# A change to a kernel

A Trainium2 kernel in Tile for eight cores. Each change is traced through the code before it is run; then its result is given, and at the end why.

## The inputs

From the reference program:

~~~python
D_MODEL = 2048
BATCH = 1
SEQ = 512
DEPTH = 1
CHUNK = 64
Q_BLOCK = 128
SB_HEAD_DIM = 64
SB_WIDTH = D_MODEL // 2
SB_HEADS = SB_WIDTH // SB_HEAD_DIM
CONV_GROUP_DIM = 64
CONV_WIDTH = D_MODEL // 4
CONV_GROUPS = CONV_WIDTH // CONV_GROUP_DIM
CONV_KERNEL = 31
SG_HEAD_DIM = 128
SG_WIDTH = D_MODEL // 4
SG_HEADS = SG_WIDTH // SG_HEAD_DIM
SG_CHUNK = 128
D_MIX = SB_WIDTH + CONV_WIDTH + SG_WIDTH
D_IN_PROJ = 3 * SB_WIDTH + 2 * CONV_WIDTH + 2 * SG_WIDTH
D_FF = ((8 * D_MODEL // 3 + 255) // 256) * 256
FFN_CONV_KERNEL = 3
EPS = 1e-6
kernel_name = 'hybrid_sb_conformer_sgmlp_block'
_first_inputs = setup_float32
_narrow_inputs = setup_float32
~~~

The reference program's inputs, by name, type and shape, before any split over the cores:

~~~text
x: bfloat16 [1, 512, 2048]
mix_norm: bfloat16 [1, 2048]
w_in: bfloat16 [1, 2048, 5120]
conv_w: bfloat16 [1, 31, 512]
conv_b: bfloat16 [1, 512]
conv_ln_g: bfloat16 [1, 512]
conv_ln_b: bfloat16 [1, 512]
sg_v_norm: bfloat16 [1, 512]
sg_w: bfloat16 [1, 4, 128, 128]
sg_b: bfloat16 [1, 4, 128]
merge_norm: bfloat16 [1, 2048]
w_out: bfloat16 [1, 2048, 2048]
ffn_norm: bfloat16 [1, 2048]
w_gate: bfloat16 [1, 2048, 5632]
w_up: bfloat16 [1, 2048, 5632]
ffn_conv_w: bfloat16 [1, 3, 5632]
ffn_conv_b: bfloat16 [1, 5632]
w_down: bfloat16 [1, 5632, 2048]
final_norm: bfloat16 [2048]
~~~

## The kernel

This version passes the check below. Parts that the changes do not touch are left out, as marked.

~~~python
from concourse import mybir
import concourse.bass as bass
from contextlib import ExitStack
BF = mybir.dt.bfloat16
F32 = mybir.dt.float32
F32R = mybir.dt.float32r
ACT = mybir.ActivationFunctionType
ALU = mybir.AluOpType
AX = mybir.AxisListType
ET = mybir.EngineType
EPS = 1e-6
KT = 16
CH = 256
PAD = 16
def input_shard_spec():
    a = ("core_a", "core_b", "hbm")
    return {
        "w_gate": (None, None, a),
        "w_up": (None, None, a),
        "w_down": (None, a, None),
        "w_out": (None, None, a),
        "ffn_norm": (None, a),
        "ffn_conv_w": (None, None, a),
        "ffn_conv_b": (None, a),
        "conv_w": (None, None, a),
        "conv_b": (None, a),
        "conv_ln_g": (None, a),
        "conv_ln_b": (None, a),
    }
class Merge:
    LAT = 0.17
    def __init__(self, banks=8):
        self.free = {}
        self.events = {}
        self.chains = []
        self.banks = banks
    def add(self, prio, gen):
        self.chains.append([prio, len(self.chains), gen, 0.0, None, None, None])
    def _advance(self, c):
        while True:
            try:
                step = c[2].send(c[6])
            except StopIteration:
                return False
            c[6] = None
            if step[0] == "set":
                self.events[step[1]] = c[3]
# ... lines 48 to 51 left out
            elif step[0] == "free":
                self.banks += step[1]
            else:
                c[4] = step
                return True
    def run(self):
        live = [c for c in self.chains if self._advance(c)]
        while live:
            cand = []
            for c in list(live):
                alive = True
                while alive and c[4][0] == "ev" and all(e in self.events for e in c[4][1:]):
                    c[3] = max([c[3]] + [self.events[e] for e in c[4][1:]])
                    alive = self._advance(c)
# ... lines 66 to 70 left out
                    continue
                if step[0] == "X":
                    ts = [max(c[3] + self.LAT, self.free.get(e, 0.0)) for e in "AD"]
                    k = 0 if ts[0] + step[1] <= ts[1] + step[2] else 1
                    cand.append((ts[k], c[0], c[1], c, "AD"[k], step[1 + k]))
                    continue
                if len(step) > 2 and step[2] > self.banks - (c[0] >= 10) * (step[2] > 0):
                    continue
                same = c[5] == "P" and step[0] == "P"
                t = max(c[3] if same else c[3] + self.LAT, self.free.get(step[0], 0.0))
                cand.append((t, c[0], c[1], c, step[0], step[1]))
            if not live:
                break
            assert cand, [(c[0], c[4]) for c in live]
            best = min(cand, key=lambda e: e[:3])
            limit = best[0] + 0.6 * best[5]
            best = min((e for e in cand if e[4] == best[4] and e[0] <= limit), key=lambda e: (e[1], e[0], e[2]))
            t, c, eng, dur = best[0], best[3], best[4], best[5]
            step = c[4]
            c[3] = t + dur
            self.free[eng] = c[3]
            c[5] = eng
            if step[0] == "X":
                c[6] = eng
            elif len(step) > 2:
                self.banks -= step[2]
            if not self._advance(c):
                live.remove(c)
def kernel(tc, ins, outs):
    nc = tc.nc
    out = outs[0]
    V, S, T, G, SY = nc.vector, nc.scalar, nc.tensor, nc.gpsimd, nc.sync
# ... lines 103 to 107 left out
    with tc.sbuf_pool(name="cst", bufs=1) as cp, tc.sbuf_pool(name="wts", bufs=1) as wp, \
            tc.sbuf_pool(name="act", bufs=1) as ap, tc.sbuf_pool(name="tmp", bufs=2) as tp, \
            tc.psum_pool(name="ps", bufs=8) as pp, ExitStack() as late:
        stg = ExitStack()
        sa = stg.enter_context(tc.sbuf_pool(name="sa", bufs=1))
        late.enter_context(tc.manual_schedule(engines={ET.PE, ET.Activation, ET.DVE, ET.Pool, ET.SP}))
        def ps(name, dt=F32, n=512):
            return pp.tile([128, n], dt, name=name, tag="ps")
        x_in, w_in = ins["x"], ins["w_in"]
        xr = [sa.tile([128, 2048], BF, name=f"xrow{t}") for t in range(2)]
        xrow = xr * 2
        stg0 = sa.tile([16, 128], BF, name="stg0")
        stg1 = sa.tile([36, 64], BF, name="stg1")
        stg2 = sa.tile([4, 128], BF, name="stg2")
        stg3 = sa.tile([24, 128], BF, name="stg3")
        gv = cp.tile([128, 128], BF, name="gv")
        sgb = cp.tile([128, 128], BF, name="sgb")
        sgw = sa.tile([128, 128], BF, name="sgw")
        fg8 = sa.tile([8, 256], BF, name="fg8")
# ... lines 127 to 129 left out
        def ld(out_, in_):
            SY.dma_start(out=out_, in_=in_)
        def ld_x(t):
            ld(xrow[t][:], x_in[0, 128 * t:128 * t + 128, :])
        def new_w(name):
            return sa.tile([128, KT, 128], BF, name=name)
        def ld_w(w, o, c, n):
            ld(w[:, :, o:o + n], w_in[0, :, bass.ds(c, n)].rearrange("(k p) c -> p k c", p=128))
# ... lines 138 to 155 left out
        ld_w(w_u, 0, head * 128 + 4096, 128)
        ld(gv[:], ins["sg_v_norm"][0:1, bass.ds(head * 128, 128)].to_broadcast([128, 128]))
        ld(sgb[:], ins["sg_b"][0, bass.ds(head, 1), :].to_broadcast([128, 128]))
        ld_w(w_v, 0, head * 128 + 4608, 128)
        recent = []
        def bulk(out_, in_):
            d = SY.dma_start(out=out_, in_=in_)
            if len(recent) >= 3:
                tc.add_manual_dep(d.ins, recent[-3].ins.name,
                                  mybir.DependencyInfo(mybir.DependencyClass.Sync, mybir.DependencyReason.DATA),
                                  reason="bound the bulk loads in flight")
            recent.append(d)
        xo = ap.tile([128, 4, 256], BF, name="xo")
        wo_a = wp.tile([128, 8, 256], BF, name="wo_a")
        wo_b = wp.tile([128, 4, 256], BF, name="wo_b")
        wo_c = wp.tile([128, 4, 256], BF, name="wo_c")
        wo = ins["w_out"]
        wg = [wp.tile([128, KT, n], BF, name=f"wg{i}") for i, n in enumerate((384, 320))]
        wu = [wp.tile([128, KT, n], BF, name=f"wu{i}") for i, n in enumerate((384, 320))]
        def loads():
            yield ("ev", "xp01", "xp11", "sq0", "sq1")
            ld_x(2)
# ... lines 178 to 189 left out
            for i, (c0, n) in enumerate(((0, 384), (384, 320))):
                for w, nm in ((wg, "w_gate"), (wu, "w_up")):
                    for q in range(4):
                        bulk(w[i][:, 4 * q:4 * q + 4, :],
                             ins[nm][0, 512 * q:512 * q + 512, c0:c0 + n].rearrange("(k p) c -> p k c", p=128))
            yield ("set", "loads")
        ident = cp.tile([128, 128], BF, name="ident")
        G.memset(ident[:], 1.0)
        G.affine_select(out=ident[:], in_=ident[:], pattern=[[-1, 128]], compare_op=ALU.is_equal, fill=0.0, base=0, channel_multiplier=1)
        identf = cp.tile([128, 128], F32, name="identf")
        neg = cp.tile([128, 128], BF, name="neg")
        G.memset(neg[:], 0.0)
        G.affine_select(out=neg[:], in_=neg[:], pattern=[[1, 128]], compare_op=ALU.is_gt, fill=-1e38, base=0, channel_multiplier=-1)
        trif = sa.tile([128, 128], F32, name="trif")
        G.memset(trif[:], -1.0)
        G.affine_select(out=trif[:], in_=trif[:], pattern=[[-1, 128]], compare_op=ALU.is_ge, fill=0.0, base=0, channel_multiplier=1)
        tri = cp.tile([128, 128], F32R, name="tri")
        negonef = sa.tile([128, 128], F32, name="negonef")
        G.memset(negonef[:], -1.0)
        negone = cp.tile([128, 128], F32R, name="negone")
        onesf = cp.tile([128, 128], F32, name="onesf")
        G.memset(onesf[:], 1.0)
        ones = cp.tile([128, 128], BF, name="ones")
        G.memset(ones[:], 1.0)
        j128 = cp.tile([128, 128], BF, name="j128")
        G.memset(j128[:], 1.0 / 128)
        bm = cp.tile([128, 128], BF, name="bm")
        G.memset(bm[:], 0.0)
        G.memset(bm[0:64, 0:64], 1.0 / 64)
        G.memset(bm[64:128, 64:128], 1.0 / 64)
        cbm = sa.tile([128, 128], F32, name="cbm")
        cmat = cp.tile([128, 64], F32, name="cmat")
        m8 = cp.tile([128, 128], F32, name="m8")
        G.memset(m8[:], 1.0)
        G.affine_select(out=m8[:], in_=m8[:], pattern=[[-8, 16], [0, 8]], compare_op=ALU.is_ge, fill=0.0, base=0, channel_multiplier=1)
        G.affine_select(out=m8[:], in_=m8[:], pattern=[[8, 16], [0, 8]], compare_op=ALU.is_ge, fill=0.0, base=7, channel_multiplier=-1)
        epsc = cp.tile([128, 1], F32, name="epsc")
        G.memset(epsc[:], EPS)
        zeroc = cp.tile([128, 1], F32, name="zeroc")
        G.memset(zeroc[:], 0.0)
        sel8 = cp.tile([8, 128], BF, name="sel8")
        G.memset(sel8[:], 1.0)
        G.affine_select(out=sel8[:], in_=sel8[:], pattern=[[0, 16], [1, 8]], compare_op=ALU.is_equal, fill=0.0, base=0, channel_multiplier=-1)
        gT = cp.tile([128, 16], F32, name="gT")
        cc_ = cp.tile([128, 28], F32, name="cc_")
        rsc = [cp.tile([128, 2], F32, name=f"rsc{c}") for c in range(2)]
        rsu = [ap.tile([128, 128], F32, name=f"rsu{c}") for c in range(2)]
        sq4 = cp.tile([128, 8], F32, name="sq4")
        rsel = [cp.tile([128, 1], F32, name=f"rsel{c}") for c in range(2)]
        rsb = [ap.tile([128, CH], F32, name=f"rsb{c}") for c in range(2)]
        dC0 = ap.tile([128, 8, 516], BF, name="dC0")
        cv_ = cp.tile([128, 36], F32, name="cv_")
        coef = cp.tile([128, 32], F32, name="coef")
        toep = cp.tile([128, 32, 64], BF, name="toep")
        bcen = cp.tile([128, 1], F32, name="bcen")
        sgwT = cp.tile([128, 128], BF, name="sgwT")
        fg = cp.tile([128, 256], F32, name="fg")
        hT = [sa.tile([128, KT, CH], BF, name=f"hT{c}") for c in range(2)]
        qT = [ap.tile([128, CH], BF, name=f"qT{c}") for c in range(2)]
        kT = [ap.tile([128, CH], BF, name=f"kT{c}") for c in range(2)]
        vv = [ap.tile([128, 2, 128], BF, name=f"vv{c}") for c in range(2)]
        ht = ap.tile([128, PAD + 256], BF, name="ht")
        G.memset(ht[:, 0:PAD], 0.0)
        pS = [ap.tile([128, CH], BF, name=f"pS{c}") for c in range(2)]
        pG = [ap.tile([128, 128], BF, name=f"pG{c}") for c in range(2)]
        pB = [ap.tile([64, CH], BF, name=f"pB{c}") for c in range(2)]
        dS = [ap.tile([128, 8, CH], BF, name=f"dS{c}") for c in range(2)]
        dG = [ap.tile([128, 8, 128], BF, name=f"dG{c}") for c in range(2)]
        dB = [ap.tile([128, 4, CH], BF, name=f"dB{c}") for c in range(2)]
        halo = [ap.tile([128, 6, 2], F32, name=f"halo{c}") for c in range(3)]
        G.memset(halo[0][:], 0.0)
        cstack = [None]
        cc = None
        sems = []
        def open_cc(n, dests):
            nonlocal cc, sems
            if cstack[0] is not None:
                cstack[0].close()
            cstack[0] = ExitStack()
            cc = cstack[0].enter_context(tc.collective(replica_groups=groups, sems=n, shared_outs=dests))
            sems = list(cc.sems)
        def send(out_, src, **kw):
            s = sems.pop(0)
            inc = cc.remote_dma_broadcast_einops(out_, src, remote_sem=s, **kw)
            cc.wait_inc(s, inc, acquire=[out_])
        def rsqrt_(out_, in_, tmp, scale=1.0):
            S.activation(tmp, in_, ACT.Ln, bias=epsc[0:in_.shape[0]], scale=scale)
            S.activation(out_, tmp, ACT.Exp, scale=-0.5)
        def cpy(e, out_, in_, scale=None):
            if e == "A":
                S.activation(out_, in_, ACT.Copy, scale=1.0 if scale is None else scale)
            elif scale is None:
                V.tensor_copy(out_, in_)
            else:
                V.tensor_scalar(out_, in_, scale, None, ALU.mult)
        def mf(n):
            return n / 1950.0
        def mm(n):
            return n / 2400.0
        def col(r):
            return cc_[:, r:r + 1]
        def prep():
            yield ("at", 3.9)
            yield ("P", 0.1, 1)
            p = ps("gps", BF, 1024)
            T.transpose(p[:, 0:16], stg0[:], ident[0:16, 0:16])
            yield ("D", 0.1)
            V.tensor_copy(gT[:], p[:, 0:16])
            yield ("free", 1)
            yield ("set", "gT")
            yield ("D", 0.5)
            V.tensor_copy(identf[:], ident[:])
            V.tensor_tensor(cbm[:], identf[:], bm[:], ALU.subtract)
            V.tensor_tensor(cmat[:], cbm[:, 0:64], cbm[:, 64:128], ALU.add)
            V.memset(coef[:], 0.0)
            yield ("D", 0.3)
            V.tensor_copy(tri[:], trif[:])
            V.tensor_copy(negone[:], negonef[:])
            yield ("at", 10.2)
            yield ("P", 0.2, 1)
            p = ps("vps", BF, 1024)
            T.transpose(p[0:64, 0:NR], stg1[0:NR, :], ident[0:NR, 0:NR])
            T.transpose(p[64:128, 0:NR], stg1[0:NR, :], ident[0:NR, 0:NR])
            yield ("D", 0.5)
            V.tensor_copy(cv_[:, 0:NR], p[:, 0:NR])
            V.tensor_copy(coef[0:64, 0:31], cv_[0:64, r_cw + 30:r_cw - 1:-1])
            V.tensor_copy(coef[64:128, 1:32], cv_[64:128, r_cw + 30:r_cw - 1:-1])
            yield ("free", 1)
            yield ("P", 0.2, 1)
            p2 = ps("bps")
            T.matmul(p2[:, 0:1], lhsT=cbm[:], rhs=cv_[:, r_cb:r_cb + 1], start=True, stop=True)
            yield ("D", 1.1)
            V.tensor_copy(bcen[:], p2[:, 0:1])
            V.tensor_tensor(toep[:, 0:16, :], cmat[:].unsqueeze(1).to_broadcast([128, 16, 64]),
                            coef[:, 0:16].unsqueeze(2).to_broadcast([128, 16, 64]), ALU.mult)
            yield ("free", 1)
            yield ("D", 1.1)
            V.tensor_tensor(toep[:, 16:32, :], cmat[:].unsqueeze(1).to_broadcast([128, 16, 64]),
                            coef[:, 16:32].unsqueeze(2).to_broadcast([128, 16, 64]), ALU.mult)
            yield ("set", "toep")
            yield ("at", 17.0)
            yield ("P", 0.2, 1)
            p3 = ps("wps", BF, 1024)
            T.transpose(p3[:, 0:128], sgw[:], ident[:])
            yield ("D", 0.3)
            V.tensor_copy(sgwT[:], p3[:, 0:128])
            V.memset(sgwT[64:128, 0:64], 0.0)
            yield ("free", 1)
            yield ("set", "sgwT")
            yield ("P", 0.2, 1)
            p4 = ps("cps", BF, 1024)
            T.transpose(p4[:, 0:4], stg2[:], ident[0:4, 0:4])
            yield ("D", 0.1)
            V.tensor_copy(cc_[:, 0:4], p4[:, 0:4])
            yield ("free", 1)
            yield ("set", "cc")
            yield ("ev", "loads")
            yield ("at", 30.0)
            yield ("P", 0.2, 1)
            p4 = ps("cps", BF, 1024)
            T.transpose(p4[:, 0:24], stg3[:], ident[0:24, 0:24])
            yield ("P", 0.2, 1)
            p5 = ps("fgps")
            T.matmul(p5[:, 0:256], lhsT=sel8[:], rhs=fg8[:], start=True, stop=True)
            yield ("D", 0.1)
            V.tensor_copy(cc_[:, 4:28], p4[:, 0:24])
            yield ("free", 1)
            yield ("set", "cf")
            yield ("D", 0.35)
            V.tensor_copy(fg[:], p5[:, 0:256])
            yield ("free", 1)
            yield ("set", "fg")
        def rows(t, at):
            c = t // 2
            if t > 1:
                yield ("ev", "loads")
            yield ("at", at)
            sq = sa.tile([128, 2048], BF, name="sq", tag="sq")
            if c == 0:
                yield ("A", 1.9)
                S.activation(sq[:], xrow[t][:], ACT.Square, accum_out=rsc[c][:, t % 2:t % 2 + 1])
            else:
                for i in range(4):
                    yield ("A", 0.55)
                    S.activation(sq[:, 512 * i:512 * i + 512], xrow[t][:, 512 * i:512 * i + 512], ACT.Square,
                                 accum_out=sq4[:, 4 * (t % 2) + i:4 * (t % 2) + i + 1])
                yield ("D", 0.1)
                V.tensor_reduce(rsc[c][:, t % 2:t % 2 + 1], sq4[:, 4 * (t % 2):4 * (t % 2) + 4], AX.X, ALU.add)
            yield ("set", f"sq{t}")
        def rsum(c):
            yield ("ev", f"sq{2 * c}", f"sq{2 * c + 1}")
            yield ("A", 0.4)
            rsqrt_(rsc[c][:], rsc[c][:], rsc[c][:], 1.0 / 2048)
            yield ("set", f"rsc{c}")
            yield ("D", 0.4)
            dg = tp.tile([128, CH], F32, name="dg", tag="t1", bufs=4)
            for t in range(2):
                V.tensor_scalar(dg[:, 128 * t:128 * t + 128], identf[:], rsc[c][:, t:t + 1], None, ALU.mult)
            V.tensor_copy(rsel[c][:], rsc[c][:, bass.ds(par, 1)])
            yield ("P", 0.45, 1)
            p = ps("rsp")
            T.matmul(p[:, 0:CH], lhsT=onesf[:], rhs=dg[:], start=True, stop=True)
            yield ("D", 0.36)
            V.tensor_copy(rsb[c][:], p[:, 0:CH])
            V.tensor_copy(rsu[c][:], rsb[c][:, bass.ds(par * 128, 128)])
            yield ("free", 1)
            yield ("set", f"rsb{c}")
        def xpose(t, at):
            c, cs = t // 2, slice(128 * (t % 2), 128 * (t % 2) + 128)
            yield ("ev", "gT", *(["loads"] if t > 1 else []))
            yield ("at", at)
            ks = []
            for b in range(2):
                yield ("P", 8 * mm(128) * (2 if c == 0 else 1), 1)
                p = ps("xps", BF, 1024)
                for kk in range(8):
                    T.transpose(p[:, kk * 128:kk * 128 + 128], xrow[t][:, (8 * b + kk) * 128:(8 * b + kk) * 128 + 128], ident[:])
                yield ("set", f"xp{t}{b}")
                ks.append(p)
            for b, o in ((0, 0), (0, 4), (1, 0), (1, 4)):
                p = ks[b]
                e = yield ("X", 1.04, 0.62)
                if e == "D":
                    V.tensor_tensor(hT[c][:, 8 * b + o:8 * b + o + 4, cs], p[:, 128 * o:128 * (o + 4)].rearrange("p (k t) -> p k t", k=4),
                                    gT[:, 8 * b + o:8 * b + o + 4].unsqueeze(2).to_broadcast([128, 4, 128]), ALU.mult)
                else:
                    for kk in range(o, o + 4):
                        S.activation(hT[c][:, 8 * b + kk, cs], p[:, kk * 128:kk * 128 + 128],
                                     ACT.Copy, scale=gT[:, 8 * b + kk:8 * b + kk + 1])
                if o:
                    yield ("free", 1)
                else:
                    yield ("lat", -0.9)
            yield ("lat", 0.2)
            yield ("set", f"hT{t}")
        def xsel(c):
            yield ("ev", f"hT{2 * c}", f"hT{2 * c + 1}")
            yield ("D", 0.6)
            xs = sa.tile([128, KT, 128], BF, name="xs", tag="xs")
            xs_t[c] = xs
            V.tensor_copy(xs[:], hT[c][:, :, bass.ds(par * 128, 128)])
            yield ("set", f"xs{c}")
        xs_t = {}
        def acc(p, w, lhs, rhs, n, first=True):
            for k4 in range(0, KT, 4):
                yield ("P", 4 * mm(n)) if k4 else ("P", 4 * mm(n), 1 if first else 0)
                if k4 == 0 and first:
                    p.append(ps(w))
                for k in range(k4, k4 + 4):
                    T.matmul(p[0][:, 0:n] if first else p[0][:, 128:128 + n],
                             lhsT=lhs(k), rhs=rhs(k), start=k == 0, stop=k == KT - 1)
        def proj(c, w, name):
            p = []
            yield from acc(p, name, lambda k: w[:, k, :], lambda k: hT[c][:, k, :], CH)
            return p[0]
        def qkv(c, at):
            yield ("ev", f"hT{2 * c}", f"hT{2 * c + 1}")
            yield ("at", at)
            p = yield from proj(c, w_q, "qps")
            yield ("set", f"pq{c}")
            yield ("ev", f"rsb{c}")
            yield ("D", 0.42)
            V.scalar_tensor_tensor(qT[c][:], p[:, 0:CH], 0.125, rsb[c][:], ALU.mult, ALU.mult)
            yield ("free", 1)
            yield ("set", f"q{c}")
        def kproj(c, at):
            yield ("ev", f"hT{2 * c}", f"hT{2 * c + 1}")
            yield ("at", at)
            p = yield from proj(c, w_k, "kps")
            yield ("set", f"pk{c}")
            yield ("ev", f"rsb{c}")
            yield ("D", 0.36)
            V.tensor_tensor(kT[c][:], p[:, 0:CH], rsb[c][:], ALU.mult)
            yield ("free", 1)
            yield ("set", f"k{c}")
        def vproj(c, at):
            yield ("ev", f"hT{2 * c}", f"hT{2 * c + 1}")
            yield ("ev", "loads")
            yield ("at", at)
            p = []
# ... lines 470 to 472 left out
            for t in range(2):
                e = yield ("X", 0.26, 0.22)
                cpy(e, vv[c][:, t, :], p[0][:, 128 * t:128 * t + 128], rsc[c][:, t:t + 1])
            yield ("free", 1)
            yield ("set", f"v{c}")
        def att_head(c, h, st):
            yield ("ev", *[f"{n}{i}" for n in "qk" for i in range(c + 1)])
            nb = 2 * c + 2
            width = [CH if i <= 2 * c else 128 for i in range(nb)]
            banks = [[0, 1]] if c == 0 else [[0, 1], [2, 3]]
            hp = slice(64 * h, 64 * h + 64)
            z, sp, wt, off, tot = {}, {}, {}, {}, []
            for blk in banks:
# ... lines 486 to 490 left out
                yield ("P", mm(o) + 0.05 * len(blk) + 0.1, 1)
                zt = ps("zt")
                for n, i in enumerate(blk):
                    q0 = CH - width[i]
                    T.matmul(zt[:, off[i]:off[i] + width[i]], lhsT=kT[i // 2][hp, 128 * (i % 2):128 * (i % 2) + 128],
                             rhs=qT[c][hp, q0:CH], start=n == 0, stop=True, skip_group_check=True)
                    if i >= 2 * c:
                        T.matmul(zt[:, off[i]:off[i] + 128], lhsT=ident[:], rhs=neg[:], start=False, stop=True, skip_group_check=True)
                    z[i] = zt
            es = []
            for b, blk in enumerate(banks):
                o = tot[b]
                yield ("D", 0.12 + o / 960)
                e1 = tp.tile([128, 512], F32, name="e1", tag="e1", bufs=6)
                V.tensor_scalar(e1[:, 0:o], z[blk[0]][:, 0:o], 40.0, None, ALU.min)
                es.append(e1)
            for b, blk in enumerate(banks):
# ... lines 508 to 512 left out
            for b, blk in enumerate(banks):
                o = tot[b]
                yield ("D", 0.12 + o / 960)
                spt = tp.tile([128, 512], F32R, name="spt", tag="e1", bufs=6)
# ... lines 517 to 520 left out
            for b in reversed(range(len(banks))):
# ... lines 522 to 525 left out
                for i in blk:
                    for i2 in range(i, nb):
                        w2 = width[i2]
                        oo = off[i] + width[i] - w2
                        T.matmul(zt[:, oo:oo + w2], lhsT=(tri if i2 == i else negone)[:],
                                 rhs=sp[i2][:, off[i2]:off[i2] + w2], start=False, stop=True, skip_group_check=True)
            for b, blk in enumerate(banks):
                o = tot[b]
                yield ("A", 0.16 + o / 1400)
                w_ = tp.tile([128, 512], BF, name="w_", tag="w_", bufs=4)
# ... lines 536 to 540 left out
            own = "own" not in st
            st["own"] = True
            yield ("P", mm(sum(width)) + 0.1, 1 if own else 0)
            if "ops" not in st:
                st["ops"] = ps("ops")
            for i in range(nb):
                T.matmul(st["ops"][hp, CH - width[i]:CH], lhsT=vv[i // 2][:, i % 2, hp], rhs=wt[i][:, off[i]:off[i] + width[i]],
                         start=i == 0, stop=i == nb - 1, skip_group_check=True)
            yield ("set", f"av{c}{h}")
        def att_tail(c, st):
# ... lines 551 to 553 left out
            sq = tp.tile([128, CH], BF, name="asq", tag="sqb", bufs=3)
# ... lines 555 to 558 left out
            rs = tp.tile([128, CH], F32, name="ars", tag="t1", bufs=4)
# ... lines 560 to 565 left out
        def conv(c, at):
# ... lines 567 to 572 left out
            e = tp.tile([64, CH], F32, name="ce", tag="t1", bufs=4)
# ... lines 574 to 594 left out
            sq = tp.tile([128, 128], BF, name="csq", tag="csq")
# ... lines 596 to 600 left out
            rs = tp.tile([128, 128], F32, name="crs", tag="crs")
# ... lines 602 to 604 left out
            yn = tp.tile([128, 128], F32, name="cyn", tag="cyn")
            V.scalar_tensor_tensor(yn[:], y[:, 0:128], bcen[:], rs[:], ALU.add, ALU.mult)
            V.tensor_scalar(yn[:], yn[:], cv_[:, r_lg:r_lg + 1], cv_[:, r_lb:r_lb + 1], ALU.mult, ALU.add)
            e2 = tp.tile([128, 128], F32, name="ce2", tag="ce2")
# ... lines 609 to 617 left out
            sq2 = tp.tile([128, 128], BF, name="csq2", tag="csq")
# ... lines 619 to 623 left out
            rs2 = tp.tile([128, 128], F32, name="crs2", tag="crs")
# ... lines 625 to 631 left out
        def sgu(c, at):
# ... lines 633 to 642 left out
            x = tp.tile([128, CH], F32, name="gx", tag="t1", bufs=4)
            g = tp.tile([128, CH], F32, name="gg", tag="gg")
            e = tp.tile([128, CH], F32, name="ge", tag="t1", bufs=4)
# ... lines 646 to 662 left out
            sq = tp.tile([128, 128], BF, name="gsq", tag="gsq")
            ss = tp.tile([128, 2], F32, name="gss", tag="gss")
# ... lines 665 to 667 left out
            vn = tp.tile([128, 128], BF, name="vn", tag="vn")
            V.scalar_tensor_tensor(vn[:], g[:, 128:256], ss[:, 1:2], gv[:], ALU.mult, ALU.mult)
            yield ("ev", "sgwT")
            yield ("P", 0.12, 1)
            mp = ps("mp")
            T.matmul(mp[:, 0:128], lhsT=vn[:], rhs=sgwT[:], start=True, stop=True)
            yield ("D", 0.5)
            y = tp.tile([128, 128], F32, name="gy", tag="gy")
            V.tensor_tensor(y[:], mp[:, 0:128], sgb[:], ALU.add)
            V.tensor_tensor(y[:], y[:], g[:, 0:128], ALU.mult)
            yield ("free", 1)
            yield ("A", 0.2)
            sq2 = tp.tile([128, 128], BF, name="gsq2", tag="gsq")
            S.activation(sq2[:], y[:], ACT.Square)
            yield ("P", 0.12, 1)
            m2 = ps("gm2")
            T.matmul(m2[:, 0:128], lhsT=j128[:], rhs=sq2[:], start=True, stop=True)
            yield ("A", 0.5)
            rs = tp.tile([128, 128], F32, name="grs", tag="crs")
            rsqrt_(rs[:], m2[:, 0:128], rs[:])
            yield ("ev", "cc")
            yield ("D", 0.26)
            V.scalar_tensor_tensor(pG[c][:], y[:], col(r_mg), rs[:], ALU.mult, ALU.mult)
            yield ("free", 1)
            yield ("set", f"sg{c}")
        late_t = {"dC": [dC0], "pC": [ap.tile([128, 516], BF, name=f"pC{c}") for c in range(2)],
                  "x1t": [ap.tile([128, 256], F32, name=f"x1t{t}") for t in range(4)],
                  "rs2b": rsb}
        def switch():
            yield ("ev", "pq1", "pk1", "pv1", "pc1", "pu1", "loads")
            stg.close()
            sb = late.enter_context(tc.sbuf_pool(name="sb", bufs=1, reuse_waits="tile"))
            L = late_t
            L["act"] = [sb.tile([128, 6, CH], BF, name=f"act{c}") for c in range(2)]
            L["dR"] = [sb.tile([128, 8, 256], BF, name=f"dR{t}")[:] for t in range(2)] + [d[:] for d in dS]
            L["dO"] = [sb.tile([128, 8, 256], BF, name=f"dO{t}")[:] for t in range(2)]
            L["dO"] += [dC0[:, :, 256 * t:256 * t + 256] for t in range(2)]
            L["dC"].append(sb.tile([128, 8, 516], BF, name="dC1"))
            L["wgu"] = sb.tile([128, KT, 128], BF, name="wgu")
            L["pt"] = [sb.tile([128, 2048], BF, name=f"pt{t}") for t in range(2)] * 2
            L["wd"] = [sb.tile([128, 2048], BF, name=f"wd{j}") for j in range(6)]
# ... lines 709 to 711 left out
            for j in range(6):
                n = 128 if j < 5 else 64
                bulk(L["wd"][j][0:n, :], ins["w_down"][0, 128 * j:128 * j + n, :])
            yield ("set", "sb")
        def comm():
            L = late_t
# ... lines 718 to 723 left out
            yield ("ev", "sb")
            open_cc(4, [L["dC"][1][:]] + L["dR"][:2] + L["dO"][:1])
            for kind, c in (("pC", 1), ("pt", 0), ("pt", 1), ("po", 0)):
                yield ("ev", f"{kind}{c}")
# ... lines 728 to 730 left out
            yield ("ev", "up05", "wo11")
            open_cc(5, [L["dO"][1], dC0[:]] + L["dR"][2:])
            for kind, c in (("po", 1), ("pt", 2), ("pt", 3), ("po", 2), ("po", 3)):
                yield ("ev", f"{kind}{c}")
# ... lines 735 to 737 left out
        def tx(kind, c):
# ... lines 739 to 746 left out
            elif kind == "pt":
                send(late_t["dR"][c], late_t["pt"][c][:].rearrange("p (b c) -> p b c", c=256),
                     rearrange="R (S t) b c -> S (t b) R c")
            else:
                send(late_t["dO"][c], po_t[c][:], repeat="R p c -> S p R c")
        x1f_t, po_t, fps = {}, {}, {}
        def wout(c):
            L = late_t
            yield ("ev", f"tx_conv{c}", f"tx_sg{c}", "loads")
            yield ("lat", 3.0)
            pw = []
            for m in range(2):
                cs = slice(128 * m, 128 * m + 128)
                yield ("P", 10 * mm(CH), 1)
                p = ps("wop")
                pv = p[:, 0:CH]
                pw.append(p)
                for t in range(2):
                    T.matmul(p[:, 128 * t:128 * t + 128], lhsT=xo[:, 2 * c + t, cs], rhs=ident[:],
                             start=t == 0, stop=False, skip_group_check=True)
                for f in range(4):
                    T.matmul(pv, lhsT=wo_b[:, f, cs], rhs=dB[c][:, f, :], start=False, stop=False, skip_group_check=True)
                for h in range(4):
                    T.matmul(pv, lhsT=wo_c[:, h, cs], rhs=dG[c][:, 2 * h:2 * h + 2, :],
                             start=False, stop=False, skip_group_check=True)
            yield ("ev", f"tx_pS{c}")
            yield ("lat", 3.8)
            for m in range(2):
                cs = slice(128 * m, 128 * m + 128)
                yield ("P", 8 * mm(CH))
                for r in range(8):
                    T.matmul(pw[m][:, 0:CH], lhsT=wo_a[:, r, cs], rhs=dS[c][:, r, :], start=False, stop=r == 7, skip_group_check=True)
                yield ("set", f"wo{c}{m}")
            yield ("lat", -0.6)
            sqs, x1f = [], []
            for m in range(2):
                yield ("A", 0.36)
                sq = tp.tile([128, CH], BF, name="wsq", tag="sqb", bufs=3)
                S.activation(sq[:], pw[m][:, 0:CH], ACT.Square)
                sqs.append(sq)
                yield ("lat", -0.4)
                e = yield ("X", 0.36, 0.36)
                cpy(e, L["pC"][c][:, 256 * m:256 * m + 256], pw[m][:, 0:CH], col(r_fn + m))
            yield ("P", 0.2, 1)
            sp = ps("ssp")
            for t in range(2):
                for m in range(2):
# ... lines 794 to 799 left out
            for m in range(2):
                e = yield ("X", 0.36, 0.36)
                f = tp.tile([128, CH], F32, name="x1f", tag="t1", bufs=4)
# ... lines 803 to 805 left out
            for t in range(2):
                yield ("P", 0.5, 1)
                p = ps("x1p")
                for m in range(2):
                    T.transpose(p[:, 128 * m:128 * m + 128], x1f[m][:, 128 * t:128 * t + 128], identf[:])
                e = yield ("X", 0.36, 0.36)
                cpy(e, L["x1t"][2 * c + t][:], p[:, 0:256])
                yield ("free", 1)
        def scale(c):
            L = late_t
            yield ("ev", f"tx_pC{c}")
            yield ("lat", 4.8)
            ss = tp.tile([128, 2], F32, name="fss", tag="fss")
            yield ("D", 0.15)
            V.tensor_reduce(ss[:], L["dC"][c][:, :, 512:516].rearrange("p r (l t) -> p t r l", l=2), AX.XY, ALU.add)
            yield ("A", 0.4)
            rsqrt_(ss[:], ss[:], ss[:], 1.0 / 2048)
            yield ("D", 0.3)
            dg = tp.tile([128, CH], F32, name="dg", tag="t1", bufs=4)
            for t in range(2):
                V.tensor_scalar(dg[:, 128 * t:128 * t + 128], identf[:], ss[:, t:t + 1], None, ALU.mult)
            yield ("P", 0.45, 1)
            p = ps("rsp")
            T.matmul(p[:, 0:CH], lhsT=onesf[:], rhs=dg[:], start=True, stop=True)
            yield ("D", 0.36)
            V.tensor_copy(L["rs2b"][c][:], p[:, 0:CH])
            yield ("free", 1)
            yield ("set", f"rs2b{c}")
        def wslice(w, j):
            return w[j // 3], 128 * (j % 3)
        def wgu():
            yield ("ev", "sb")
            yield ("at", 58.0)
            for o, w in ((0, wg), (64, wu)):
                yield ("D", 0.6)
                V.tensor_copy(late_t["wgu"][:, :, o:o + 64], w[1][:, :, 256:320])
            yield ("set", "wgu")
        def up_pe(c):
            L = late_t
            yield ("ev", f"tx_pC{c}")
            yield ("lat", 4.6)
            def hk(k):
                return L["dC"][c][:, k // 2, 256 * (k % 2):256 * (k % 2) + 256]
            for j in range(6):
                if j == 5:
                    yield ("ev", "wgu")
                gu = []
                for w in ((wg, wu) if j < 5 else (None,)):
                    for k4 in range(0, KT, 4):
                        yield ("P", 4 * mf(CH)) if k4 else ("P", 4 * mf(CH), 1)
                        if k4 == 0:
                            gu.append(ps("fps"))
                        for k in range(k4, k4 + 4):
                            if w is None:
                                lhs = L["wgu"][:, k, :]
                            else:
                                wt_, o = wslice(w, j)
                                lhs = wt_[:, k, o:o + 128]
# ... lines 864 to 866 left out
        def up_post(c):
            L = late_t
            yield ("ev", f"rs2b{c}", "cf", "sb")
            for j in range(6):
                n = 128 if j < 5 else 64
                yield ("ev", f"up{c}{j}")
                gu = fps[c, j]
                gpv = gu[0][0:n, 0:CH]
                upv = gu[1][:, 0:CH] if j < 5 else gu[0][64:128, 0:CH]
                rs = L["rs2b"][c]
                yield ("D", 0.5)
                gs = tp.tile([128, 2 + CH], F32, name="gs", tag="gs", bufs=3)
                V.tensor_copy(gs[0:n, 0:2], halo[c][0:n, j, :])
                V.tensor_tensor(gs[0:n, 2:2 + CH], gpv, rs[0:n, :], ALU.mult)
                yield ("A", 0.31)
                fw = [5 * k + j if j < 5 else 15 + k for k in range(3)]
                fw = [cc_[0:n, 4 + r:5 + r] for r in fw]
                cv = tp.tile([128, CH], F32, name="cv", tag="cv", bufs=2)
# ... lines 885 to 889 left out
                u = tp.tile([128, CH], F32, name="fu", tag="fu", bufs=2)
                V.tensor_tensor(u[0:n, :], upv, rs[64 if n == 64 else 0:128, :], ALU.mult)
                yield ("free", len(gu))
                yield ("D", 0.9)
                for k in (1, 0):
                    V.scalar_tensor_tensor(cv[0:n, :], gs[0:n, k:k + CH], fw[k], cv[0:n, :], ALU.mult, ALU.add)
                e = gs[0:n, 0:CH]
                V.tensor_scalar(e, cv[0:n, :], -40.0, None, ALU.max)
                yield ("A", 1.0)
                S.activation(e, e, ACT.Exp, scale=-1.0)
# ... lines 900 to 902 left out
                yield ("D", 0.3)
                V.tensor_tensor(u[0:n, :], u[0:n, :], cv[0:n, :], ALU.mult)
                yield ("lat", 0.6)
                yield ("D", 0.3)
                V.tensor_tensor(L["act"][c][0:n, j, :], u[0:n, :], e, ALU.mult)
            yield ("set", f"act{c}")
        def down(t):
            L = late_t
# ... lines 911 to 915 left out
            for q in range(4):
                yield ("P", 3 * mf(512), 1)
                p = ps("dps")
                for j in range(6):
                    n = 128
                    if j == 3:
                        yield ("P", 3 * mf(512))
                    T.matmul(p[:], lhsT=L["act"][c][0:n, j, 128 * (t % 2):128 * (t % 2) + 128],
                             rhs=L["wd"][j][0:n, 512 * q:512 * q + 512], start=j == 0, stop=j == 5)
# ... lines 925 to 928 left out
        def down_post(t):
            L = late_t
            yield ("ev", "sb")
            pt = L["pt"][t]
            for q in range(4):
                yield ("ev", f"dq{t}{q}")
                p = fps["d", t, q]
                e = yield ("X", 0.55, 0.62)
                cpy(e, pt[:, 512 * q:512 * q + 512], p[:])
                yield ("free", 1)
            yield ("D", 0.35)
            V.tensor_tensor(pt[:, bass.ds(pid * 256, 256)], pt[:, bass.ds(pid * 256, 256)], L["x1t"][t][:], ALU.add)
            yield ("set", f"pt{t}")
            if t == 1:
                yield ("set", "dn1")
        def final(t):
            L = late_t
            yield ("ev", f"tx_pt{t}")
            yield ("lat", 3.5)
            yield ("P", 8 * mf(256), 1)
            p = ps("rps")
            for r in range(8):
                T.matmul(p[:, 0:256], lhsT=ident[:], rhs=L["dR"][t][:, r, :], start=r == 0, stop=r == 7)
            yield ("ev", "fg")
            sq = tp.tile([128, 256], BF, name="osq", tag="sqb", bufs=3)
            ss = tp.tile([128, 2], F32, name="oss", tag="oss")
            yield ("A", 0.5)
            S.activation(sq[:], p[:, 0:256], ACT.Square, accum_out=ss[:, 0:1])
            yield ("P", 0.1, 1)
            p2 = ps("rp2")
            T.matmul(p2[:, 0:1], lhsT=m8[:], rhs=ss[:, 0:1], start=True, stop=True)
            yield ("A", 0.4)
            rsqrt_(ss[:, 1:2], p2[:, 0:1], ss[:, 1:2], 1.0 / 2048)
            po = tp.tile([128, 256], BF, name="po", tag="po")
            po_t[t] = po
            yield ("D", 0.4)
            V.scalar_tensor_tensor(po[:], p[:, 0:256], ss[:, 1:2], fg[:], ALU.mult, ALU.mult)
            yield ("free", 2)
            yield ("set", f"po{t}")
            yield ("ev", f"tx_po{t}")
            yield ("lat", 3.5)
            yield ("S", 0.1)
            SY.dma_start(
                out=out[0, 128 * t:128 * t + 128, :].rearrange("(r t) (b c) -> (t b) r c", r=8, c=256),
                in_=L["dO"][t])
            yield ("set", f"st{t}")
        mg = Merge()
        mg.add(0, prep())
        for t in range(4):
            mg.add(4 + 10 * (t // 2), rows(t, (4.0, 5.6, 22.4, 26.8)[t]))
            mg.add(2 + 10 * (t // 2), xpose(t, (4.2, 5.9, 22.8, 27.2)[t]))
        for c in range(2):
            st = {}
            pr = 3 + 10 * c
            mg.add(pr - 1, rsum(c))
            mg.add(pr - 1, xsel(c))
            mg.add(pr, conv(c, 9.4))
# ... lines 986 to 992 left out
        mg.add(0, comm())
        mg.add(0, loads())
        mg.add(0, switch())
        mg.add(2, wout(0))
# ... lines 997 to 1010 left out
~~~

## The check

Each version is built for the chip and then run in the instruction-level simulator with its race detector on. The run must end, and the outputs must be finite and agree with the reference within bounds. A version can fail by a data race, a semaphore race, a deadlock, NaN or inf, wrong values, a read of memory that it has not written, or a refusal by the build. The simulator fills memory that was never written with NaN and refuses most reads of bytes that still belong to an earlier tile. Tile gives a tile its slot at its first write; tiles of one tag take their slots in the order in which the code first writes them, while other ready work may be reordered; a deadlock over slots is found when the kernel is built.

## Change 1, to the kernel above

~~~diff
--- before.py
+++ after.py
@@ -83,7 +83,7 @@
                 break
             assert cand, [(c[0], c[4]) for c in live]
             best = min(cand, key=lambda e: e[:3])
-            limit = best[0] + 0.6 * best[5]
+            limit = best[0] + best[5] * (1.0 if best[1] >= 10 and best[4] != "P" else 0.6)
             best = min((e for e in cand if e[4] == best[4] and e[0] <= limit), key=lambda e: (e[1], e[0], e[2]))
             t, c, eng, dur = best[0], best[3], best[4], best[5]
             step = c[4]
@@ -207,8 +207,6 @@
         negonef = sa.tile([128, 128], F32, name="negonef")
         G.memset(negonef[:], -1.0)
         negone = cp.tile([128, 128], F32R, name="negone")
-        onesf = cp.tile([128, 128], F32, name="onesf")
-        G.memset(onesf[:], 1.0)
         ones = cp.tile([128, 128], BF, name="ones")
         G.memset(ones[:], 1.0)
         j128 = cp.tile([128, 128], BF, name="j128")
@@ -318,14 +316,13 @@
             yield ("P", 0.2, 1)
             p2 = ps("bps")
             T.matmul(p2[:, 0:1], lhsT=cbm[:], rhs=cv_[:, r_cb:r_cb + 1], start=True, stop=True)
-            yield ("D", 1.1)
+            yield ("D", 0.1)
             V.tensor_copy(bcen[:], p2[:, 0:1])
-            V.tensor_tensor(toep[:, 0:16, :], cmat[:].unsqueeze(1).to_broadcast([128, 16, 64]),
-                            coef[:, 0:16].unsqueeze(2).to_broadcast([128, 16, 64]), ALU.mult)
-            yield ("free", 1)
-            yield ("D", 1.1)
-            V.tensor_tensor(toep[:, 16:32, :], cmat[:].unsqueeze(1).to_broadcast([128, 16, 64]),
-                            coef[:, 16:32].unsqueeze(2).to_broadcast([128, 16, 64]), ALU.mult)
+            yield ("free", 1)
+            for i in (0, 16):
+                yield ("G", 2.0)
+                G.tensor_tensor(toep[:, i:i + 16, :], cmat[:].unsqueeze(1).to_broadcast([128, 16, 64]),
+                                coef[:, i:i + 16].unsqueeze(2).to_broadcast([128, 16, 64]), ALU.mult)
             yield ("set", "toep")
             yield ("at", 17.0)
             yield ("P", 0.2, 1)
@@ -362,7 +359,7 @@
         def rows(t, at):
             c = t // 2
             if t > 1:
-                yield ("ev", "loads")
+                yield ("ev", "loads", f"sq{t - 1}")
             yield ("at", at)
             sq = sa.tile([128, 2048], BF, name="sq", tag="sq")
             if c == 0:
@@ -382,13 +379,13 @@
             rsqrt_(rsc[c][:], rsc[c][:], rsc[c][:], 1.0 / 2048)
             yield ("set", f"rsc{c}")
             yield ("D", 0.4)
-            dg = tp.tile([128, CH], F32, name="dg", tag="t1", bufs=4)
+            dg = tp.tile([128, CH], F32R, name="dg", tag="t1", bufs=4)
             for t in range(2):
-                V.tensor_scalar(dg[:, 128 * t:128 * t + 128], identf[:], rsc[c][:, t:t + 1], None, ALU.mult)
+                V.tensor_scalar(dg[:, 128 * t:128 * t + 128], identf[:], rsc[c][:, t:t + 1], -1.0, ALU.mult, ALU.mult)
             V.tensor_copy(rsel[c][:], rsc[c][:, bass.ds(par, 1)])
             yield ("P", 0.45, 1)
             p = ps("rsp")
-            T.matmul(p[:, 0:CH], lhsT=onesf[:], rhs=dg[:], start=True, stop=True)
+            T.matmul(p[:, 0:CH], lhsT=negone[:], rhs=dg[:], start=True, stop=True)
             yield ("D", 0.36)
             V.tensor_copy(rsb[c][:], p[:, 0:CH])
             V.tensor_copy(rsu[c][:], rsb[c][:, bass.ds(par * 128, 128)])
@@ -821,12 +818,12 @@
             yield ("A", 0.4)
             rsqrt_(ss[:], ss[:], ss[:], 1.0 / 2048)
             yield ("D", 0.3)
-            dg = tp.tile([128, CH], F32, name="dg", tag="t1", bufs=4)
+            dg = tp.tile([128, CH], F32R, name="dg", tag="t1", bufs=4)
             for t in range(2):
-                V.tensor_scalar(dg[:, 128 * t:128 * t + 128], identf[:], ss[:, t:t + 1], None, ALU.mult)
+                V.tensor_scalar(dg[:, 128 * t:128 * t + 128], identf[:], ss[:, t:t + 1], -1.0, ALU.mult, ALU.mult)
             yield ("P", 0.45, 1)
             p = ps("rsp")
-            T.matmul(p[:, 0:CH], lhsT=onesf[:], rhs=dg[:], start=True, stop=True)
+            T.matmul(p[:, 0:CH], lhsT=negone[:], rhs=dg[:], start=True, stop=True)
             yield ("D", 0.36)
             V.tensor_copy(L["rs2b"][c][:], p[:, 0:CH])
             yield ("free", 1)
@@ -945,10 +942,15 @@
             L = late_t
             yield ("ev", f"tx_pt{t}")
             yield ("lat", 3.5)
-            yield ("P", 8 * mf(256), 1)
-            p = ps("rps")
-            for r in range(8):
-                T.matmul(p[:, 0:256], lhsT=ident[:], rhs=L["dR"][t][:, r, :], start=r == 0, stop=r == 7)
+            if t < 3:
+                yield ("D", 2.2)
+                p = tp.tile([128, 256], F32, name="rsum", tag="fu", bufs=2)
+                V.tensor_reduce(p[:], L["dR"][t].rearrange("p r c -> p c r"), AX.X, ALU.add)
+            else:
+                yield ("P", 8 * mf(256), 1)
+                p = ps("rps")
+                for r in range(8):
+                    T.matmul(p[:, 0:256], lhsT=ident[:], rhs=L["dR"][t][:, r, :], start=r == 0, stop=r == 7)
             yield ("ev", "fg")
             sq = tp.tile([128, 256], BF, name="osq", tag="sqb", bufs=3)
             ss = tp.tile([128, 2], F32, name="oss", tag="oss")
@@ -963,7 +965,7 @@
             po_t[t] = po
             yield ("D", 0.4)
             V.scalar_tensor_tensor(po[:], p[:, 0:256], ss[:, 1:2], fg[:], ALU.mult, ALU.mult)
-            yield ("free", 2)
+            yield ("free", 1 if t < 3 else 2)
             yield ("set", f"po{t}")
             yield ("ev", f"tx_po{t}")
             yield ("lat", 3.5)
~~~

### Trace

1. The diff, in order.
 - `run`: the slack `limit` becomes a full `best[5]` when the best candidate has priority at least 10 and is not on "P". This affects emission order only.
 - `onesf` (128 columns F32 in `cp`) and its memset are removed.
 - `prep`: `bcen` gets a step of its own; the two `toep` halves move from V to G, under step key "G".
 - `rows`: t = 2, 3 also wait for event `sq{t-1}`; pool tag "sq".
 - `rsum`, `scale`: `dg` (tag "t1", 4 slots) becomes F32R and is negated; the matmul uses `negone`.
 - `final`: for t < 3 the sum of eight blocks moves from PE/PSUM to V, into an SBUF tile of tag "fu" (2 slots); the bank count freed becomes 1 or 2.

2. The slack. For a D candidate of priority 12, t = 30.0 and length 0.5, the limit moves from 30.3 to 30.5. `min((e for e in cand if e[4] == best[4] and e[0] <= limit)` still contains `best`, because its own t is below the limit, so the selection is never empty. Each chain stays in order, and the events still gate what they gated. The changed order can alter only which tiles of a shared tag are live together; steps 5 and 8 examine that.

3. `onesf`. The printed reads were `lhsT=onesf[:]` in `rsum` and `scale`, and both are replaced. Parts of `att_tail`, `conv`, `wout` and others are left out, so a further read there cannot be checked. The printed reductions elsewhere use `j128`, `m8` and other names. No printed dangling name remains.

4. `toep` on Pool. The operands are `cmat` and `coef` (F32, SBUF, broadcast to [128, 16, 64]) and the output is bf16 in SBUF. The Trainium skill's GPSIMD page forbids PSUM to this engine, and none is touched. i = 0 covers 0:16 and i = 16 covers 16:32, which are the old halves. Each Q7 core reads its own 16 partitions, whose bytes came from V, so the missing barrier between successive Pool instructions has nothing to expose: the second half does not read the first. The writes to `coef` and `cmat` precede in the same chain, and Tile adds the V-to-Pool semaphores.
 Does `Merge` accept "G"? It is neither "ev" nor "X"; `len(step)` is 2, so no bank is asked for; `self.free.get(step[0], 0.0)` gives 0.0 at the first "G" step, and the step is a normal candidate. The bank taken for `bps` is freed once, after `bcen` has read it. `yield ("set", "toep")` follows both instructions. Closed.

5. `rows`. `sq` has one slot in `sa`. For t = 2 and 3 it is written in four pieces with a yield between them. Could rows(3) first write its `sq` while rows(2) has pieces left, under the new slack? It now waits for `sq2`, set after the fourth piece and the reduce. rows(2) waits for `sq1`, which `loads` already awaited before loading `xrow[2]`. The chain sq1, sq2, sq3 has no cycle. The added wait removes a hazard.

6. `negone` in `rsum`. The arithmetic: the diagonal of `dg` is rsc × -1, and the matmul sums (-1) × (-rsc) = rsc over the partitions. Off-diagonal entries are zeros. Two scalars, one pointer and one fp32 immediate, are a legal VectorE form. Both matmul operands are F32R, the pairing that `tri` and `spt` already have, and `dg` is written by V as F32R. The 256 output columns fit half a bank. F32 and F32R tiles of tag "t1" have equal bytes, as tag "e1" already mixes them.
 Is `negone` written before the first read, with no event naming it? `prep` starts at 3.9 with priority 0: the transpose ends near 4.0, the `gT` copy near 4.3, and the 0.5 step and the 0.3 step follow on D, with priority 0 preferred when ready. That places the copy near 5 to 6. `rsum(0)` needs `sq1`, whose 1.9 step starts no earlier than 5.6, so it ends after 7.4; then come 0.4 on A and 0.4 on D before the matmul, past 8. The copy is emitted first with about two microseconds to spare, and Tile then orders the data. `scale` comes far later.

7. The reduce in `final`. `L["dR"][t]` is [128, 8, 256] for t = 0, 1 (tiles in `sb`) and for t = 2 (`dS[0][:]`). `rearrange("p r c -> p c r")` gives [128, 256, 8], and `AX.X` reduces the 8 blocks, giving 256 outputs that fill `p[:]`. The output is F32, so no low-precision accumulation arises. The source is SBUF bf16 and the instruction has one input. A remote DMA delivers the data; `cc.wait_inc(s, inc, acquire=[out_])` names the destination, and `scale` already reads such a destination on V.
 Later reads are the Square on A and `scalar_tensor_tensor` on V, both legal on SBUF, with all starts at partition 0.
 Banks: for t < 3 only `rp2` takes one, and `("free", 1 ...)` returns one. For t = 3, `rps` and `rp2` take two, and two are returned. Balanced.

8. Tag "fu", two slots. Could three tiles be live, so that a V write waits for a release standing later on V? Users are `u` in `up_post`, one at a time per chain, and the sums of final 0, 1 and 2.
 - up_post(0) should have ended before final(0), since `pt0` is built from the activations of c = 0; the wait in `down` is left out.
 - final(2) needs `tx_pt2`. In the last group of `comm` the order is po1, pt2, and `po1` is set after final(1) last reads its `p`; `po0` closed the group before it. So final(2) meets no other sum.
 - The remaining case is a `u` of up_post(1) with the sums of final(0) and final(1). One sum lives about 2.2 + 0.5 + 0.1 + 0.4 + 0.4 plus four latencies of 0.17, near 4.3. The `pt0` to `pt1` gap comes from `down(1)`: four quarters of 6 × 512/1950, about 6.3 on PE, if it runs after `down(0)`. Final(0) would then be done before final(1) writes.
 The chain priorities lie among the left-out lines, so this margin is an estimate; the printed lines show no three-way overlap.

9. Space. `onesf` leaves `cp`, no tag grows in tile size, and the `fu` tile is 256 F32 columns, the same as `u`. No increase.

10. Weighing. Operands, shapes, signs and bank counts all close on printed lines. The riskiest new access is the `rsum` tile in tag "fu". Order po1 before pt2 in `comm` closes it for final(2), and the PE time between `pt0` and `pt1` does so for final(0) and final(1). The residual possibility is a slot deadlock if the emitted order packs three live tiles together; next is an unseen use of `onesf`. The forecast is a pass.

Verdict before the run: it passes the check (chance of passing: 77 in 100).

### Result

The version passed the check.

## Why change 1 passed

A near version deadlocked:

~~~text
concourse.bass_interp.DeadlockException: Deadlock detected!
Tile sq_340 (needed by I-707, InstActivation from kernel.py::371) is waiting for a slot of tag 'sq' (without tag= or offset=, a tile's tag is its name) of pool 'sa' (bufs=1); all of that tag's slots are held by sq_339.
If the tiles on a line above must be live at the same time, raise bufs= for their tag or give some of them another tag.
Core 0, ins I-712, InstActivation from kernel.py::371 deadlocked waiting for instruction I-707, InstActivation from kernel.py::371 to start in instruction I-712
[cut]
~~~

From that version to this one:

~~~diff
--- before.py
+++ after.py
@@ -360,5 +360,5 @@
             c = t // 2
             if t > 1:
-                yield ("ev", "loads")
+                yield ("ev", "loads", f"sq{t - 1}")
             yield ("at", at)
             sq = sa.tile([128, 2048], BF, name="sq", tag="sq")
~~~

The weak place is the single slot of tag 'sq'. Rule, from the code and the message: a tile holds its slot until its accesses finish, and `tc.manual_schedule` holds Activation to the emitted order. If rows(3) issues its first Square before rows(2) has issued all four pieces, that Square waits for the slot and the remaining pieces queue behind it.

`Merge` allows this. Between steps on "A" a chain pays LAT, 0.17, because `same` covers "P" only. If rows(3) is ready when a piece of rows(2) ends at T, it is offered at T and rows(2) at T + 0.17; both have priority 14, so rows(3) goes first.

`yield ("ev", "loads", f"sq{t - 1}")` forbids it: `sq2` is set only after the fourth piece and the reduce. The near version had "loads" alone. Its message says sq_340, needed by I-707, waits for the slot held by sq_339, and I-712, the same activation line, waits for I-707 to start. I-712 is likely a later piece of rows(2).

Before the change, the start times 22.4 and 26.8 likely sufficed: the gap is 4.4, and four pieces take 4 × 0.55 + 3 × 0.17 = 2.71. The wider slack likely delayed rows(2); that link was not run separately.

On a chip. No chip run of this version is shown, and a pass in the simulator leaves that open.

The trace in hindsight. Step 5 decided it: it asked whether rows(3) could write `sq` early and closed that with `sq2`. It gave no mechanism; the 0.17 latency supplies it. Step 10 nevertheless ranked the "fu" tile riskiest.

Step 2 is false in "can alter only which tiles of a shared tag are live together": emission order also settles whether a write precedes a read that no event gates, as step 6 itself needs for `negone`. The order also moves the times in `self.free`, from which an "X" step picks A or D, so "This affects emission order only" in step 1 is too narrow as well. Step 6's "about two microseconds to spare" is low: with LAT, and rows(1) queued behind rows(0), the copies end near 5.58 and the matmul starts no earlier than 9.28, at least 3.7.

Steps 3 and 8 leaned on left-out lines; step 8's margin was an estimate. The pass settles the doubts about `onesf` and "fu" slots for this version.

To carry over. When a change alters the emission order of interleaved chains, check each one-slot tag whose tile is written in several pieces on one engine that `tc.manual_schedule` holds to that order: gate the next chain's first write with an event set after the last access, or raise `bufs=` or use another tag, because start times alone may not separate them.
